# A change to a kernel

A Trainium2 kernel in Tile. Each change is traced through the code before it is run; then its result is given, and at the end why.

## The inputs

From the reference program:

~~~python
D_MODEL = 2048
BATCH = 1
SEQ = 256
DEPTH = 1
HGRN_WIDTH = D_MODEL // 2
HGRN_HEAD_DIM = 128
HGRN_HEADS = HGRN_WIDTH // HGRN_HEAD_DIM
HGRN_CHUNK = 64
ATTN_HEAD_DIM = 64
ATTN_HEADS = (D_MODEL // 2) // ATTN_HEAD_DIM
ATTN_KV_HEADS = 4
ATTN_WIDTH = ATTN_HEADS * ATTN_HEAD_DIM
KV_WIDTH = ATTN_KV_HEADS * ATTN_HEAD_DIM
WINDOW = 128
CONV_WIDTH = D_MODEL // 2
CONV_K = 3
N_BUCKETS = 32
MAX_DISTANCE = 128
ALPHA = (2.0 * DEPTH) ** 0.25
BETA = (8.0 * DEPTH) ** -0.25
LN_EPS = 1e-5
RMS_EPS = 1e-6
SPLIT_SIZES = (
    HGRN_WIDTH, HGRN_WIDTH, HGRN_WIDTH, HGRN_WIDTH,
    ATTN_WIDTH, KV_WIDTH, KV_WIDTH, ATTN_WIDTH,
    CONV_WIDTH, CONV_WIDTH, CONV_WIDTH, CONV_WIDTH,
    D_MODEL, D_MODEL, D_MODEL,
)
N_IN = sum(SPLIT_SIZES)
kernel_name = "hybrid_hgrn2_swa_sink_shortconv_gated_merge"
_first_inputs = setup_inputs
_narrow_inputs = setup_inputs
_drawn_inputs = setup_inputs
def setup_inputs(seed: int = 0) -> dict:
    key = jax.random.key(seed)
    ks = jax.random.split(key, 13)
    nrm = jax.random.normal
    f32 = jnp.float32
    return {
        "x": nrm(ks[0], (BATCH, SEQ, D_MODEL), f32),
        "w_in": nrm(ks[1], (DEPTH, D_MODEL, N_IN), f32) * D_MODEL ** -0.5,
        "w_proj_hgrn": nrm(ks[2], (DEPTH, HGRN_WIDTH, D_MODEL), f32) * (HGRN_WIDTH ** -0.5 * BETA),
        "w_proj_attn": nrm(ks[3], (DEPTH, ATTN_WIDTH, D_MODEL), f32) * (ATTN_WIDTH ** -0.5 * BETA),
        "w_proj_conv": nrm(ks[4], (DEPTH, CONV_WIDTH, D_MODEL), f32) * (CONV_WIDTH ** -0.5 * BETA),
        "w_out": nrm(ks[5], (DEPTH, D_MODEL, D_MODEL), f32) * (D_MODEL ** -0.5 * BETA),
        "lb_param": nrm(ks[6], (DEPTH, HGRN_WIDTH), f32) * 0.5,
        "hgrn_norm_g": 1.0 + 0.02 * nrm(ks[7], (DEPTH, HGRN_WIDTH), f32),
        "attn_sinks": nrm(ks[8], (DEPTH, ATTN_HEADS), f32),
        "conv_w": nrm(ks[9], (DEPTH, CONV_K, CONV_WIDTH), f32) * CONV_K ** -0.5,
        "rel_bias": nrm(ks[10], (N_BUCKETS, ATTN_HEADS), f32) * 0.1,
        "ln_g": 1.0 + 0.02 * nrm(ks[11], (DEPTH, D_MODEL), f32),
        "ln_b": 0.02 * nrm(ks[12], (DEPTH, D_MODEL), f32),
    }
def setup_inputs(seed=0):
    import zlib
    import numpy as np
    out = dict(_first_inputs(seed))
    spreads = {}
    factors = {'w_proj_attn': 2.895,
     'hgrn_norm_g': 8.0,
     'attn_sinks': 8.0,
     'rel_bias': 8.0,
     'ln_g': 2.91,
     'ln_b': 2.906}
    for name, (base, spread) in spreads.items():
        noise = np.random.default_rng([zlib.crc32(name.encode()), seed]).standard_normal(out[name].shape)
        drawn = base * np.exp(spread * noise) if base else spread * noise
        out[name] = __import__('jax').numpy.asarray(drawn.astype(out[name].dtype))
    for name, factor in factors.items():
        out[name] = (out[name] * factor).astype(out[name].dtype)
    return out
def setup_inputs(seed=0):
    out = dict(_narrow_inputs(seed))
    wider = {'hgrn_norm_g': 5.31, 'attn_sinks': 3.42, 'ln_g': 3.27, 'ln_b': 3.27}
    for name, times in wider.items():
        mean = out[name].mean()
        out[name] = (mean + times * (out[name] - mean)).astype(out[name].dtype)
    return out
def setup_inputs(seed=0):
    import zlib
    import numpy as np
    out = dict(_drawn_inputs(seed))
    spreads = {}
    factors = {}
    for name, (base, spread) in spreads.items():
        noise = np.random.default_rng([zlib.crc32(name.encode()), seed]).standard_normal(out[name].shape)
        drawn = base * np.exp(spread * noise) if base else spread * noise
        out[name] = __import__('jax').numpy.asarray(drawn.astype(out[name].dtype))
    for name, factor in factors.items():
        out[name] = (out[name] * factor).astype(out[name].dtype)
    return out
~~~

## The kernel

This version passes the check below.

~~~python
import math
from contextlib import ExitStack
import numpy as np
import concourse.bass as bass
import concourse.tile as tile
from concourse import mybir
from concourse.masks import make_identity
F32 = mybir.dt.float32
F32R = mybir.dt.float32r
U8 = mybir.dt.uint8
AF = mybir.ActivationFunctionType
ALU = mybir.AluOpType
AX = mybir.AxisListType
P = 128
T = 256
D = 2048
KT = D // P
NC = 512
HW = 1024
HD = 128
AH = 16
DH = 64
KVH = 4
ALPHA = 2.0 ** 0.25
LN_EPS = 1e-5
RMS_EPS = 1e-6
NEG = -3.0e38
LEVELS = (4, 8, 16)
EYE, NEAR, FAR, MASKS = 0, {1: 128, 2: 192}, 320, 512
BIG = 2.0 ** 64
LN_BIG = 64.0 * math.log(2.0)
HALF = 1024
W2 = 8
WARM = 2
POOL = 512
AI, AG, MA, MB, MC = 0, 2, 4, 8, 12
AQ, AFG, BQ, BG, BK, BV = 0, 4, 8, 12, 16, 17
CB, CC, CX, CG = 18, 22, 26, 30
def hybrid_kernel(ctx, tc, a, out):
    nc = tc.nc
    PSUM = bass.MemoryType.PSUM
    const = ctx.enter_context(tc.tile_pool(name="const", bufs=1))
    rawp = ctx.enter_context(tc.tile_pool(name="rawp", bufs=3))
    hip = ctx.enter_context(tc.tile_pool(name="hip", bufs=4))
    lop = ctx.enter_context(tc.tile_pool(name="lop", bufs=4))
    w8 = ctx.enter_context(tc.tile_pool(name="w8", bufs=12))
    w4 = ctx.enter_context(tc.tile_pool(name="w4", bufs=7))
    sm = ctx.enter_context(tc.tile_pool(name="sm", bufs=4))
    drp = ctx.enter_context(tc.tile_pool(name="drp", bufs=1, space=bass.MemoryType.DRAM))
    accp = ctx.enter_context(tc.tile_pool(name="accp", bufs=4, space=PSUM))
    bgp = ctx.enter_context(tc.tile_pool(name="bgp", bufs=4, space=PSUM))
    def t8(shape, name, dt=F32):
        return w8.tile(shape, dt, tag="w8", name=name)
    def t4(shape, name, dt=F32):
        return w4.tile(shape, dt, tag="w4", name=name)
    def t2(shape, name, dt=F32):
        return w4.tile(shape, dt, tag="w2", name=name, bufs=W2)
    def bank(name):
        return bgp.tile([P, NC], F32, tag="bg", name=name)
    def f32(ap):
        return ap.bitcast(F32)
    xs = [t8([P, 4, 2, T], f"xs{i}", F32R) for i in range(4)]
    def split_to(dst, src):
        nc.scalar.copy(out=dst[:, :, 0], in_=src)
        nc.vector.tensor_sub(out=dst[:, :, 1], in0=src, in1=f32(dst[:, :, 0]))
    def load_x(k0, n):
        xr = t4([P, n, T], f"xr{k0}")
        nc.sync.dma_start(out=xr, in_=a["xT"][:, k0 : k0 + n])
        return xs[k0 // 4][:, k0 % 4 : k0 % 4 + n], xr
    tasks = []
    def pump(n=1):
        while n and tasks:
            try:
                next(tasks[0])
                n -= 1
            except StopIteration:
                tasks.pop(0)
    def load_granule(src):
        raw = rawp.tile([P, 2, HALF], F32, tag="raw", name="raw")
        nc.sync.dma_start(out=raw, in_=src.rearrange("p (s n) -> p s n", s=2))
        return raw
    def split_w(r, hi=None, lo=None):
        hi = hi if hi is not None else hip.tile([P, HALF], F32R, tag="hi", name="hi")
        lo = lo if lo is not None else lop.tile([P, HALF], F32R, tag="lo", name="lo")
        nc.scalar.copy(out=hi, in_=r)
        nc.vector.tensor_sub(out=lo, in0=r, in1=f32(hi))
        return hi, lo
    def first_granule(src, k0, pieces):
        raw = rawp.tile([P, 2 * HALF], F32, tag="raw", name="raw")
        loaded = []
        at = 0
        for n in pieces:
            x = load_x(k0 + at, n)
            c = slice(at * NC, (at + n) * NC)
            nc.sync.dma_start(out=raw[:, c], in_=src[:, c])
            loaded.append((x, c))
            at += n
        halves = []
        for x, c in loaded:
            split_to(*x)
            if c.start % HALF == 0:
                halves.append((hip.tile([P, HALF], F32R, tag="hi", name="hi"), lop.tile([P, HALF], F32R, tag="lo", name="lo")))
            w = slice(c.start % HALF, c.start % HALF + c.stop - c.start)
            split_w(raw[:, c], *[y[:, w] for y in halves[-1]])
        return halves
    def accumulators():
        return [accp.tile([P, NC], F32, tag="acc", name="acc") for _ in range(2)]
    def rows(acc, xk, hi, lo, ts, first, last):
        nc.tensor.matmul(out=acc, lhsT=xk[:, 0, ts], rhs=hi, start=first, stop=False)
        nc.tensor.matmul(out=acc, lhsT=xk[:, 1, ts], rhs=hi, start=False, stop=False)
        nc.tensor.matmul(out=acc, lhsT=xk[:, 0, ts], rhs=lo, start=False, stop=last)
    def columns(acc, xk, hi, lo, first, last):
        if not first:
            nc.tensor.matmul(out=acc[:, :T], lhsT=lo, rhs=xk[:, 0], start=False, stop=False)
        nc.tensor.matmul(out=acc, lhsT=hi, rhs=xk, start=first, stop=last)
        if first:
            nc.tensor.matmul(out=acc[:, :T], lhsT=lo, rhs=xk[:, 0], start=False, stop=False)
    def gemm(src, xs, n, major, first=None):
        acc = accumulators()
        per = HALF // n
        kt = src.shape[0] * 2 * per
        k = 0
        for g in range(src.shape[0]):
            if first:
                halves = first_granule(src[g], k, first[g])
            else:
                raw = load_granule(src[g])
            for s in range(2):
                hi, lo = halves[s] if first else split_w(raw[:, s])
                for j in range(per):
                    xk = xs[k // 4][:, k % 4]
                    for b in range(2):
                        c = slice(b * P, b * P + P)
                        if major == "rows":
                            w = slice(j * n, j * n + n)
                            rows(acc[b][:, :n], xk, hi[:, w], lo[:, w], c, k == 0, k == kt - 1)
                        else:
                            w = slice(j * n + b * P, j * n + b * P + P)
                            columns(acc[b], xk, hi[:, w], lo[:, w], k == 0, k == kt - 1)
                    k += 1
                pump()
        return acc
    def rows512(c, first=None):
        return gemm(a["w_rows"][c], xs, NC, "rows", first)
    def columns256(c):
        return gemm(a["w_cols"][c], xs, T, "columns")
    def total(out, acc, p=slice(0, P)):
        rest = sm.tile([P, T], F32, name="rest", bufs=3)
        nc.scalar.copy(out=rest[p], in_=acc[p, T:])
        nc.vector.tensor_add(out=out, in0=acc[p, :T], in1=rest[p])
    def swish(out, x, scale=1.0):
        nc.scalar.activation(out=out, in_=x, func=AF.Sigmoid)
        nc.vector.scalar_tensor_tensor(out=out, in0=x, scalar=scale, in1=out, op0=ALU.mult, op1=ALU.mult)
    def constants():
        c = {}
        c["ident"] = const.tile([P, P], F32, name="ident")
        make_identity(nc, c["ident"])
        one = t2([P, P], "one")
        nc.vector.memset(one, 1.0)
        c["ones"] = const.tile([P, P], F32R, name="ones")
        nc.vector.tensor_copy(out=c["ones"], in_=one)
        c["mhalf"] = const.tile([P, 8], F32, name="mhalf")
        nc.vector.memset(c["mhalf"], -0.5)
        c["lnw"] = const.tile([P, 1], F32, name="lneps")
        nc.vector.memset(c["lnw"], LN_EPS)
        c["mask"] = const.tile([P, MASKS], U8, name="mask")
        mask = t4([P, MASKS], "maskf")
        nc.sync.dma_start(out=mask, in_=a["mask"])
        nc.vector.tensor_copy(out=c["mask"], in_=mask)
        c["gn"] = const.tile([P, HW], F32, name="gn")
        nc.sync.dma_start(out=c["gn"], in_=a["hgrn_norm_g"].partition_broadcast(P))
        c["cw"] = const.tile([P, 8, 3], F32, name="cw")
        nc.sync.dma_start(out=c["cw"], in_=a["conv_w"])
        c["sink"] = const.tile([P, AH], F32, name="sink")
        nc.sync.dma_start(out=c["sink"], in_=a["attn_sinks"].partition_broadcast(P))
        c["nsink"] = const.tile([P, AH], F32, name="nsink")
        nc.vector.tensor_scalar_mul(c["nsink"], c["sink"], -1.0)
        lbp = sm.tile([P, 8], F32, name="lbp")
        nc.sync.dma_start(out=lbp, in_=a["lb_param"])
        e = sm.tile([P, 8], F32, name="lbe")
        nc.vector.tensor_sub(out=e, in0=lbp, in1=lbp)
        nc.scalar.activation(out=e, in_=e, func=AF.Exp)
        r = sm.tile([P, 8], F32, name="lbr")
        nc.vector.reciprocal(out=r, in_=e)
        nc.vector.tensor_mul(out=e, in0=e, in1=r)
        c["lb"] = const.tile([P, 8], F32, name="lb")
        nc.vector.tensor_sub(out=c["lb"], in0=e, in1=e)
        c["oml"] = const.tile([P, 8], F32, name="oml")
        nc.vector.tensor_scalar(out=c["oml"], in0=c["lb"], scalar1=-1.0, scalar2=1.0,
                                op0=ALU.mult, op1=ALU.add)
        return c
    def load_bias(c):
        rb = sm.tile([32, AH], F32, name="rb")
        nc.gpsimd.dma_start(out=rb, in_=a["rel_bias"])
        oh = t4([32, 384], "oh")
        nc.gpsimd.dma_start(out=oh, in_=a["onehot"])
        neg = t4([AH, 384], "neg")
        nc.gpsimd.dma_start(out=neg, in_=a["negmask"].partition_broadcast(AH))
        ps = bank("bias_ps")
        nc.tensor.matmul(out=ps[:AH, :384], lhsT=rb, rhs=oh, start=True, stop=True)
        nc.vector.tensor_add(out=neg, in0=ps[:AH, :384], in1=neg)
        dr = drp.tile([AH, 384], F32, name="bias_dr")
        nc.gpsimd.dma_start(out=dr, in_=neg)
        c["bias"] = dr
    def transpose_pairs(srcs, name):
        for i in range(0, len(srcs), 2):
            ps = bank(name)
            for j in range(2):
                for t in range(2):
                    o = (2 * j + t) * P
                    nc.tensor.transpose(out=ps[:, o : o + P], in_=srcs[i + j][t], identity=C["ident"])
            yield i, ps.rearrange("p (j t) -> p j t", j=2)
    def rows_out(acc, name, silu=False):
        y = t4([P, 2, NC], name)
        for t in range(2):
            if silu:
                swish(y[:, t], acc[t])
            else:
                nc.scalar.copy(out=y[:, t], in_=acc[t])
        return y
    def forget(hf, u, f, acc):
        for b in range(2):
            total(f[:, b], acc[b])
        nc.scalar.activation(out=f, in_=f, func=AF.Sigmoid)
        for b in range(2):
            h = 4 * hf + 2 * u + b
            nc.vector.tensor_scalar(out=f[:, b], in0=f[:, b], scalar1=C["oml"][:, h : h + 1],
                                    scalar2=C["lb"][:, h : h + 1], op0=ALU.mult, op1=ALU.add)
    def hgrn(hf, fk, q, v, gate):
        f, k = fk[:, 0], fk[:, 1]
        nc.vector.tensor_scalar(out=k, in0=f, scalar1=-1.0, scalar2=1.0, op0=ALU.mult, op1=ALU.add)
        yield
        ps_ = t8([P, 2, 4, T], "PS")
        pre, suf = ps_[:, 0], ps_[:, 1]
        big = t4([P, 4, T], "big")
        nc.vector.tensor_scalar(out=big, in0=f, scalar1=2.0**-32, scalar2=BIG, op0=ALU.is_lt, op1=ALU.mult)
        nc.vector.scalar_tensor_tensor(out=pre, in0=big, scalar=1.0, in1=f, op0=ALU.max, op1=ALU.mult)
        nc.scalar.activation(out=pre, in_=pre, func=AF.Ln)
        yield
        nc.vector.scalar_tensor_tensor(out=pre, in0=big, scalar=-LN_BIG / BIG, in1=pre, op0=ALU.mult, op1=ALU.add)
        nc.gpsimd.memset(suf, 0.0)
        yield
        st = t8([P, 4, 2, P], "st")
        nc.gpsimd.memset(st, 0.0)
        kp = t8([P, 2, 4, T], "kp")
        nc.gpsimd.memset(kp, 0.0)
        def near(e, dst, mask):
            hi, lo = t2([P, 512], "nh", F32R), t2([P, 512], "nl", F32R)
            nc.scalar.copy(out=hi, in_=e)
            nc.vector.tensor_sub(out=lo, in0=e, in1=f32(hi))
            yield
            ps = bank("near")
            nc.tensor.matmul(out=ps, lhsT=C["ones"], rhs=hi, start=True, stop=False)
            nc.tensor.matmul(out=ps, lhsT=C["ones"], rhs=lo, start=False, stop=True)
            r = mask.shape[-1]
            nc.vector.copy_predicated(out=dst, mask=mask, data=ps.rearrange("p (x b r) -> p x b r", x=dst.shape[1], r=r))
        for i in range(2):
            e = t2([P, 2, T], "e")
            nc.vector.tensor_mul(out=e, in0=q[:, 2 * i : 2 * i + 2], in1=k[:, 2 * i : 2 * i + 2])
            yield from near(e.rearrange("p h t -> p (h t)"), st[:, 2 * i : 2 * i + 2].rearrange("p h t (o r) -> p (h t) o r", o=1),
                 C["mask"][:, EYE : EYE + P].rearrange("p (a o r) -> p a o r", a=1, o=1).to_broadcast([P, 4, 1, P]))
            yield
        s01 = None
        for n, h in enumerate((1, 2, 4, 8, 16, 32, 64, 128)):
            nb = T // (2 * h)
            def halves(x, h=h):
                y = x.rearrange("p h t -> p (h t)").rearrange("p (b two r) -> p b two r", two=2, r=h)
                return y[:, :, 0], y[:, :, 1]
            qlo, qup = halves(q)
            klo, kup = halves(k)
            plo, pup = halves(pre)
            slo, sup = halves(suf)
            flo, fup = halves(f)
            qc = t2([P, 4, P], "qc")
            qv = qc.rearrange("p h t -> p (h t)").rearrange("p (b r) -> p b r", r=h)
            kk = kp[:, n % 2]
            if h == 1:
                nc.vector.tensor_mul(out=qv, in0=qup, in1=fup)
                kv = klo
            else:
                eu = t2([P, 512], "eu")
                el = t2([P, 512], "el")
                euv = eu.rearrange("p (b r) -> p b r", r=h)
                elv = el.rearrange("p (b r) -> p b r", r=h)
                nc.scalar.activation(out=euv, in_=pup, func=AF.Exp)
                nc.scalar.activation(out=elv, in_=slo, func=AF.Exp)
                nc.vector.tensor_mul(out=qv, in0=qup, in1=euv)
                kv = elv if h == 2 else halves(kk)[0]
                nc.vector.tensor_mul(out=kv, in0=klo, in1=elv)
            if h < 128:
                nc.vector.tensor_add(out=slo, in0=slo, in1=pup[:, :, h - 1 : h].to_broadcast([P, 4 * nb, h]))
                nc.vector.tensor_add(out=pup, in0=pup, in1=plo[:, :, h - 1 : h].to_broadcast([P, 4 * nb, h]))
            yield
            if h < 128:
                b = 64 // h
                dst = st.rearrange("p h t (b two r) -> p (h t) b two r", two=2, r=h)[:, :, :, 1]
            if h <= 2:
                for j in range(h):
                    e = t2([P, 512], "e")
                    nc.vector.tensor_mul(out=e.rearrange("p (b r) -> p b r", r=h), in0=qv,
                                         in1=kv[:, :, j : j + 1].to_broadcast([P, 4 * nb, h]))
                    yield from near(e, dst, C["mask"][:, NEAR[h] + 64 * j : NEAR[h] + 64 * j + 64]
                         .rearrange("p (a b r) -> p a b r", a=1, r=h).to_broadcast([P, 8, b, h]))
                    yield
                continue
            ps = bank("lev")
            if 32 <= h < 128:
                for hd in range(4):
                    for t in range(2):
                        for i in range(b):
                            s_ = slice(2 * h * i, 2 * h * i + h)
                            o = (2 * hd + t) * h
                            nc.tensor.matmul(out=ps[s_, o : o + h],
                                             lhsT=kk[:, hd, t * P + s_.start : t * P + s_.stop],
                                             rhs=qc[:, hd, t * 64 + i * h : t * 64 + i * h + h], start=True, stop=True)
                for i in range(b):
                    s_ = slice(2 * h * i, 2 * h * i + h)
                    nc.scalar.copy(out=dst[s_, :, i], in_=ps[s_, : 8 * h].rearrange("p (x r) -> p x r", x=8))
            elif h < 128:
                for hd in range(4):
                    for t in range(2):
                        o = (2 * hd + t) * 16
                        for i in range(4):
                            nc.tensor.matmul(out=ps[32 * i : 32 * i + 32, o : o + 16],
                                             lhsT=kk[:, hd, t * P + 32 * i : t * P + 32 * i + 32],
                                             rhs=qc[:, hd, t * 64 + 16 * i : t * 64 + 16 * i + 16],
                                             start=True, stop=True)
                for i in range(4):
                    r_ = slice(32 * i, 32 * i + 32)
                    m = (C["mask"][r_, FAR + 64 * (n - 2) + 16 * i : FAR + 64 * (n - 2) + 16 * i + 16]
                         .rearrange("p (a b r) -> p a b r", a=1, r=h).to_broadcast([32, 8, 16 // h, h]))
                    nc.vector.copy_predicated(out=dst[r_, :, 16 // h * i : 16 // h * (i + 1)], mask=m,
                                              data=ps[r_, : 8 * 16].rearrange("p (x b r) -> p x b r", x=8, r=h))
            else:
                for hd in range(4):
                    nc.tensor.matmul(out=ps[:, hd * P : hd * P + P], lhsT=kk[:, hd, 0:P], rhs=qc[:, hd],
                                     start=True, stop=True)
                s01 = t2([P, 4, P], "s01")
                nc.scalar.copy(out=s01, in_=ps.rearrange("p (h t) -> p h t", h=4))
            yield
        ss = sm.tile([P, 8], F32, name="ss")
        pvs = []
        for t in range(2):
            ps = bank("pv")
            for hd in range(4):
                c = slice(hd * P, hd * P + P)
                if t:
                    nc.tensor.matmul(out=ps[:, c], lhsT=s01[:, hd], rhs=v[:, 0, c], start=True, stop=False)
                nc.tensor.matmul(out=ps[:, c], lhsT=st[:, hd, t], rhs=v[:, t, c], start=(t == 0), stop=True)
            for hd in range(4):
                sq = sm.tile([P, P], F32, name="sq", bufs=1)
                nc.scalar.activation(out=sq, in_=ps[:, hd * P : hd * P + P], func=AF.Square,
                                     accum_out=ss[:, 4 * t + hd : 4 * t + hd + 1])
            pvs.append(ps)
            yield
        nc.vector.tensor_scalar(out=ss, in0=ss, scalar1=1.0 / HD, scalar2=RMS_EPS, op0=ALU.mult, op1=ALU.add)
        rs = sm.tile([P, 8], F32, name="rs")
        nc.gpsimd.tensor_tensor(out=rs, in0=ss, in1=C["mhalf"], op=ALU.pow)
        o = t4([P, 2, NC], "oa")
        for t in range(2):
            for hd in range(4):
                c = slice(hd * P, hd * P + P)
                nc.vector.scalar_tensor_tensor(out=o[:, t, c], in0=pvs[t][:, c], scalar=rs[:, 4 * t + hd : 4 * t + hd + 1],
                                               in1=gate[:, t, c], op0=ALU.mult, op1=ALU.mult)
        yield
        outs["a"].append(t8([P, 4, 2, T], "oa", F32R))
        for i, ps in transpose_pairs([[o[:, t, h * P : h * P + P] for t in range(2)] for h in range(4)], "oaT"):
            split_to(outs["a"][hf][:, i : i + 2], ps)
            yield
    def attn(hf, q, kz, v, gate):
        bias = t8([P, 8, 256], "bias")
        dr = C["bias"]
        nc.gpsimd.dma_start(
            out=bias, in_=bass.AP(dr.tensor, dr.offset + hf * 8 * 384, [[1, P], [384, 8], [1, 256]]))
        bias = bias.rearrange("p (two x) k -> p x two k", two=2)
        yield
        yield
        y = t4([P, 4, T], "yb")
        hh = slice(8 * hf, 8 * hf + 8)
        sink = C["sink"][:, hh].rearrange("p (two x) -> p x two", two=2)
        nsink = C["nsink"][:, hh].rearrange("p (two x) -> p x two", two=2)
        for blk in range(2):
            nk = 128 * (blk + 1)
            for g in range(2):
                xx = slice(2 * g, 2 * g + 2)
                s = t4([P, 2, 2, nk], "s")
                for x in range(2):
                    if x == 0 or blk:
                        ps = bank("sc")
                    o_ = (x * 2 * nk) % NC
                    for i, (m, n) in enumerate(((0, 0), (1, 0), (0, 1))):
                        nc.tensor.matmul(out=ps[:, o_ : o_ + 2 * nk], lhsT=q[:, 2 * g + x, m, blk * P : blk * P + P],
                                         rhs=kz[n][:, hf, :, 0:nk], start=(i == 0), stop=(i == 2))
                    if blk:
                        nc.vector.scalar_tensor_tensor(
                            out=s[:, x], in0=ps.rearrange("p (two k) -> p two k", two=2), scalar=DH**-0.5,
                            in1=bias[:, 2 * g + x, :, nk - 1 :: -1], op0=ALU.mult, op1=ALU.add)
                if not blk:
                    for x in range(2):
                        nc.vector.scalar_tensor_tensor(
                            out=s[:, x], in0=ps[:, x * 256 : x * 256 + 256].rearrange("p (two k) -> p two k", two=2),
                            scalar=DH**-0.5, in1=bias[:, 2 * g + x, :, nk - 1 :: -1], op0=ALU.mult, op1=ALU.add)
                nm = sm.tile([P, 2, 2], F32, name="nm")
                nc.vector.tensor_reduce(out=nm, in_=s, op=ALU.max, axis=AX.X, negate=True)
                nc.vector.tensor_tensor(out=nm, in0=nm, in1=nsink[:, xx], op=ALU.min)
                es = sm.tile([P, 2, 2], F32, name="es")
                nc.vector.tensor_add(out=es, in0=nm, in1=sink[:, xx])
                den = sm.tile([P, 2, 2], F32, name="den")
                nc.scalar.activation(out=es, in_=es, func=AF.Exp)
                for x in range(2):
                    for w in range(2):
                        nc.scalar.activation(out=s[:, x, w], in_=s[:, x, w], func=AF.Exp, bias=nm[:, x, w : w + 1],
                                             accum_out=den[:, x, w : w + 1])
                nc.vector.tensor_add(out=den, in0=den, in1=es)
                nc.vector.reciprocal(out=den, in_=den)
                nc.vector.tensor_mul(out=s, in0=s, in1=den.rearrange("p x (w o) -> p x w o", o=1)
                                     .to_broadcast([P, 2, 2, nk]))
                yield
                yield
                yield
                pT = [t4([P, blk + 1, NC], "pT", F32R) for _ in range(2)]
                for j in range(blk + 1):
                    ps = bank("pT")
                    for x in range(4):
                        nc.tensor.transpose(out=ps[:, x * P : x * P + P], in_=s[:, x // 2, x % 2, j * P : j * P + P],
                                            identity=C["ident"])
                    nc.scalar.copy(out=pT[0][:, j], in_=ps)
                    nc.vector.tensor_sub(out=pT[1][:, j], in0=ps, in1=f32(pT[0][:, j]))
                yield
                yield
                ps = bank("pvb")
                c = slice(hf * P, hf * P + P)
                for j in range(blk + 1):
                    for i, (m, n) in enumerate(((0, 0), (1, 0), (0, 1))):
                        nc.tensor.matmul(out=ps, lhsT=v[m][:, j, c], rhs=pT[n][:, j],
                                         start=(j == 0 and i == 0), stop=(j == blk and i == 2))
                for w in range(2):
                    r = slice(64 * w, 64 * w + 64)
                    q_ = slice(blk * P, blk * P + P)
                    nc.vector.tensor_mul(out=y[r, xx, q_], in0=ps[r].rearrange("p (x two q) -> p x two q", x=2, two=2)[:, :, w],
                                         in1=gate[r, xx, q_])
                yield
        outs["b"].append(t8([P, 4, 2, T], "ob", F32R))
        split_to(outs["b"][hf], y)
    def conv(u):
        acc = columns256(CC + u)
        h = t2([P, 2, T], "hc")
        for b in range(2):
            total(h[:, b], acc[b])
        acc = columns256(CX + u)
        y = t2([P, 2, T], "yc")
        for b in range(2):
            total(y[:, b], acc[b])
        hp = t4([P, 2, T + 2], "hp")
        nc.vector.memset(hp[:, :, 0:2], 0.0)
        nc.vector.tensor_mul(out=hp[:, :, 2:], in0=h, in1=y)
        for b in range(2):
            w = C["cw"][:, 2 * u + b]
            nc.scalar.mul(out=y[:, b], in_=hp[:, b, 0:T], mul=w[:, 0:1])
            for j in (1, 2):
                nc.vector.scalar_tensor_tensor(out=y[:, b], in0=hp[:, b, j : j + T], scalar=w[:, j : j + 1],
                                               in1=y[:, b], op0=ALU.mult, op1=ALU.add)
        acc = columns256(CG + u)
        for b in range(2):
            total(h[:, b], acc[b])
        g = t2([P, 2, T], "gc")
        swish(g, h)
        nc.vector.tensor_mul(out=y, in0=y, in1=g)
        acc = columns256(CB + u)
        for b in range(2):
            total(h[:, b], acc[b])
        nc.vector.tensor_mul(out=y, in0=y, in1=h)
        if u % 2 == 0:
            outs["c"].append(t8([P, 4, 2, T], "oc", F32R))
        split_to(outs["c"][-1][:, 2 * (u % 2) : 2 * (u % 2) + 2], y)
    C = {}
    outs = {"a": [], "b": [], "c": []}
    warm = t2([P, NC], "warm")
    nc.vector.memset(warm, 0.0)
    ps = bank("warm")
    for _ in range(WARM):
        nc.tensor.matmul(out=ps, lhsT=warm[:, :P], rhs=warm, start=True, stop=True)
    first = ((1, 1, 2), (2, 2), (2, 2), (2, 2))
    for hf in range(2):
        v = rows_out(rows512(AI + hf, None if hf else first), "va")
        q = t4([P, 4, T], "qa")
        for u in range(2):
            acc = columns256(AQ + 2 * hf + u)
            qr = t2([P, 2, T], "qr")
            for b in range(2):
                total(qr[:, b], acc[b])
            swish(q[:, 2 * u : 2 * u + 2], qr, HD**-0.5)
        if hf == 0:
            C.update(constants())
        fk = t8([P, 2, 4, T], "fk")
        for u in range(2):
            forget(hf, u, fk[:, 0, 2 * u : 2 * u + 2], columns256(AFG + 2 * hf + u))
        gate = rows_out(rows512(AG + hf), "ga", silu=True)
        nc.gpsimd.tensor_mul(out=gate, in0=gate,
                             in1=C["gn"][:, hf * NC : hf * NC + NC].rearrange("p (o n) -> p o n", o=1)
                             .to_broadcast([P, 2, NC]))
        tasks.append(hgrn(hf, fk, q, v, gate))
    conv(0)
    load_bias(C)
    acc = gemm(a["w_cols"][BV], xs, T, "rows")
    vb = t4([P, 2, 2, KVH * DH], "vb", F32R)
    vb = [vb[:, i] for i in range(2)]
    for t in range(2):
        nc.scalar.copy(out=vb[0][:, t], in_=acc[t][:, 0:T])
        nc.vector.tensor_sub(out=vb[1][:, t], in0=acc[t][:, 0:T], in1=f32(vb[0][:, t]))
    acc = columns256(BK)
    kr = t2([P, 2, T], "kr")
    kz = [t8([P, 2, 2, T], f"kz{i}", F32R) for i in range(2)]
    for b in range(2):
        nc.gpsimd.memset(f32(kz[b]), 0.0)
        total(kr[:, b], acc[b])
    for w in range(2):
        r = slice(64 * w, 64 * w + 64)
        nc.scalar.copy(out=kz[0][r, :, w], in_=kr[r])
        nc.vector.tensor_sub(out=kz[1][r, :, w], in0=kr[r], in1=f32(kz[0][r, :, w]))
    for hf in range(2):
        gate = t4([P, 4, T], "gb")
        for u in range(2):
            acc = columns256(BG + 2 * hf + u)
            gr = t2([P, 2, T], "gr")
            for b in range(2):
                total(gr[:, b], acc[b])
            swish(gate[:, 2 * u : 2 * u + 2], gr)
        q = t8([P, 4, 2, T], "qb", F32R)
        for u in range(2):
            acc = columns256(BQ + 2 * hf + u)
            qr = t2([P, 2, T], "qr")
            for b in range(2):
                total(qr[:, b], acc[b])
            split_to(q[:, 2 * u : 2 * u + 2], qr)
        tasks.append(attn(hf, q, kz, vb, gate))
    for u in range(1, 4):
        conv(u)
    pump(100)
    ms = []
    def turn(m):
        dst = t8([P, 4, 2, T], "m", F32R)
        ms.append(dst)
        yield
        for i, ps in transpose_pairs([[m[:, t, c * P : c * P + P] for t in range(2)] for c in range(4)], "mT"):
            split_to(dst[:, i : i + 2], ps)
            yield
    branches = ((MA, "w_proj_hgrn", "a"), (MB, "w_proj_attn", "b"), (MC, "w_proj_conv", "c"))
    for d in range(4):
        m = t4([P, 2, NC], "merged")
        for n, (mc, wp, br) in enumerate(branches):
            acc = rows512(mc + d)
            sg = t4([P, 2, NC], "sg")
            for t in range(2):
                nc.scalar.activation(out=sg[:, t], in_=acc[t], func=AF.Sigmoid)
            acc = gemm(a[wp][d], outs[br], NC, "rows")
            for t in range(2):
                if n:
                    nc.vector.tensor_mul(out=sg[:, t], in0=acc[t], in1=sg[:, t])
                    nc.vector.tensor_add(out=m[:, t], in0=m[:, t], in1=sg[:, t])
                else:
                    nc.vector.tensor_mul(out=m[:, t], in0=acc[t], in1=sg[:, t])
        tasks.append(turn(m))
    xr = [t8([P, D], f"xres{t}") for t in range(2)]
    z = xr
    for t in range(2):
        nc.scalar.dma_start(out=xr[t], in_=a["x"][t * P : t * P + P])
    lg, lb = t8([P, D], "lg"), t8([P, D], "lbt")
    nc.scalar.dma_start(out=lg, in_=a["ln_g"].partition_broadcast(P))
    nc.scalar.dma_start(out=lb, in_=a["ln_b"].partition_broadcast(P))
    stats = [sm.tile([P, 8, 6], F32, name=f"stats{t}", bufs=1) for t in range(2)]
    def residual(t, c, acc):
        nc.vector.scalar_tensor_tensor(out=z[t][:, c], in0=xr[t][:, c], scalar=ALPHA, in1=acc,
                                       op0=ALU.mult, op1=ALU.add)
        for at in range(c.start, c.stop, T):
            nc.vector.bn_stats(out=stats[t][:, at // T], in_=z[t][:, at : at + T])
    def layer_norm(t):
        mv = sm.tile([P, 2], F32, name="mv")
        nc.vector.bn_aggr(out=mv, in_=stats[t])
        neg = sm.tile([P, 1], F32, name="nmean")
        nc.vector.tensor_scalar_mul(neg, mv[:, 0:1], -1.0)
        rstd = sm.tile([P, 1], F32, name="rstd")
        nc.scalar.activation(out=rstd, in_=mv[:, 1:2], func=AF.Sqrt, bias=C["lnw"])
        nc.vector.reciprocal(out=rstd, in_=rstd)
        pools = [slice(0, POOL // 2), slice(POOL // 2, POOL)]
        for c in pools:
            nc.scalar.activation(out=z[t][:, c], in_=z[t][:, c], func=AF.Identity, bias=neg)
            nc.gpsimd.tensor_mul(out=z[t][:, c], in0=z[t][:, c], in1=lg[:, c])
        step = (D - POOL) // 3
        for c in pools[:1] + [slice(at, at + step) for at in range(POOL, D, step)] + pools[1:]:
            y = z[t][:, c]
            if c in pools:
                nc.scalar.mul(out=y, in_=y, mul=rstd)
                nc.gpsimd.tensor_add(out=y, in0=y, in1=lb[:, c])
            else:
                nc.vector.scalar_tensor_tensor(out=y, in0=y, scalar=mv[:, 0:1], in1=lg[:, c],
                                               op0=ALU.subtract, op1=ALU.mult)
                nc.vector.scalar_tensor_tensor(out=y, in0=y, scalar=rstd, in1=lb[:, c], op0=ALU.mult, op1=ALU.add)
            (nc.scalar if c in pools else nc.sync).dma_start(out=out[t * P : t * P + P, c], in_=y)
    for n in range(3):
        acc = gemm(a["w_out"][n], ms, NC, "rows")
        for t in range(2):
            residual(t, slice(n * NC, n * NC + NC), acc[t])
    parts = []
    for g in range(4):
        raw = load_granule(a["w_out"][3, g])
        for s in range(2):
            if g >= 2:
                parts.append(split_w(raw[:, s]))
            else:
                if s == 0:
                    h8, l8 = t8([P, 2, HALF], "h8", F32R), t8([P, 2, HALF], "l8", F32R)
                parts.append(split_w(raw[:, s], h8[:, s], l8[:, s]))
    for t, at, n in ((0, 0, NC), (1, 0, T), (1, T, T)):
        acc = accp.tile([P, NC], F32, tag="acc", name="acc")[:, :n]
        for k in range(KT):
            hi, lo = parts[k // 2]
            w = slice(k % 2 * NC + at, k % 2 * NC + at + n)
            rows(acc, ms[k // 4][:, k % 4], hi[:, w], lo[:, w], slice(t * P, t * P + P), k == 0, k == KT - 1)
        residual(t, slice(3 * NC + at, 3 * NC + at + n), acc)
        if at + n == NC:
            layer_norm(t)
def _weights(w, n):
    k, m = w.shape
    per = 2 * HALF // n
    return np.ascontiguousarray(
        w.reshape(k // (P * per), per, P, m // n, n).transpose(3, 0, 2, 1, 4)
    ).reshape(m // n, k // (P * per), P, 2 * HALF)
def _w_in(w):
    segment = lambda at, width: w[:, at : at + width]
    in_rows = [segment(2048, HW), segment(3072, HW), segment(10752, 3 * D)]
    in_cols = [segment(0, HW), segment(1024, HW), _paired(segment(4096, HW)), _paired(segment(5632, HW)),
               segment(5120, 256), segment(5376, 256), segment(6656, 4 * HW)]
    return (np.concatenate([_weights(x, NC) for x in in_rows]), np.concatenate([_weights(x, T) for x in in_cols]))
def _paired(w):
    k = w.shape[0]
    return w.reshape(k, 2, 2, 4, DH).transpose(0, 1, 3, 2, 4).reshape(k, HW)
def _shape_constants():
    n_buckets, max_distance = 32, 128
    dist = np.arange(128)
    exact = n_buckets // 2
    logd = (np.log(np.maximum(dist, 1).astype(np.float32) / np.float32(exact))
            / np.float32(math.log(max_distance / exact))).astype(np.float32)
    large = exact + (logd * np.float32(n_buckets - exact)).astype(np.int32)
    bucket = np.where(dist < exact, dist, np.minimum(large, n_buckets - 1))
    onehot = np.zeros((32, 384), np.float32)
    negmask = np.full((384,), NEG, np.float32)
    for r in range(128):
        onehot[bucket[r], 127 + r] = 1.0
        negmask[127 + r] = 0.0
    mask = np.zeros((P, MASKS), np.float32)
    mask[:, EYE : EYE + P] = np.eye(P)
    for c in range(64):
        for h in (1, 2):
            for j in range(h):
                mask[2 * h * (c // h) + j, NEAR[h] + 64 * j + c] = 1
        for n, h in enumerate(LEVELS):
            b = c // h
            mask[2 * h * b : 2 * h * b + h, FAR + 64 * n + c] = 1
    return onehot, negmask, mask
def kernel(**inputs):
    import concourse.bacc as bacc
    from concourse.bass_utils import run_bass_kernel_spmd
    i = {k: np.asarray(v) for k, v in inputs.items()}
    onehot, negmask, mask = _shape_constants()
    x = np.ascontiguousarray(i["x"][0])
    w_rows, w_cols = _w_in(i["w_in"][0])
    arrays = {
        "x": x,
        "xT": np.ascontiguousarray(x.T.reshape(KT, P, T).transpose(1, 0, 2)),
        "w_rows": w_rows,
        "w_cols": w_cols,
        "w_proj_hgrn": _weights(i["w_proj_hgrn"][0], NC),
        "w_proj_attn": _weights(_paired(i["w_proj_attn"][0].T).T, NC),
        "w_proj_conv": _weights(i["w_proj_conv"][0], NC),
        "w_out": _weights(i["w_out"][0], NC),
        "lb_param": np.ascontiguousarray(i["lb_param"][0].reshape(8, P).T),
        "hgrn_norm_g": np.ascontiguousarray(i["hgrn_norm_g"][0]),
        "attn_sinks": np.ascontiguousarray(i["attn_sinks"][0]),
        "conv_w": np.ascontiguousarray(i["conv_w"][0].reshape(3, 8, P).transpose(2, 1, 0)),
        "rel_bias": np.ascontiguousarray(i["rel_bias"]),
        "ln_g": np.ascontiguousarray(i["ln_g"][0]),
        "ln_b": np.ascontiguousarray(i["ln_b"][0]),
        "onehot": onehot,
        "negmask": negmask,
        "mask": mask,
    }
    nc = bacc.Bacc("TRN2", target_bir_lowering=False, num_devices=1)
    aps = {
        k: nc.dram_tensor(f"in_{k}", v.shape, mybir.dt.from_np(v.dtype), kind="ExternalInput").ap()
        for k, v in arrays.items()
    }
    out = nc.dram_tensor("out", (T, D), F32, kind="ExternalOutput").ap()
    with tile.TileContext(nc) as tc, ExitStack() as ctx:
        hybrid_kernel(ctx, tc, aps, out)
    r = run_bass_kernel_spmd(nc, [{f"in_{k}": v for k, v in arrays.items()}], core_ids=[0])
    return r.results[0]["out"].reshape(1, T, D)
~~~

## The check

Each version is built for the chip and then run in the instruction-level simulator with its race detector on. The run must end, and the outputs must be finite and agree with the reference within bounds. A version can fail by a data race, a semaphore race, a deadlock, NaN or inf, wrong values, a read of memory that it has not written, or a refusal by the build. The simulator fills memory that was never written with NaN and refuses most reads of bytes that still belong to an earlier tile. Tile gives a tile its slot at its first write; tiles of one tag take their slots in the order in which the code first writes them, while other ready work may be reordered; a deadlock over slots is found when the kernel is built.

## Change 1, to the kernel above

~~~diff
--- before.py
+++ after.py
@@ -33,7 +33,8 @@
 W2 = 8
 WARM = 2
 POOL = 512
-AI, AG, MA, MB, MC = 0, 2, 4, 8, 12
+AI, AG, MA = 0, 2, 4
+PAIRS = (0, 1, 0, 1, 0, 1, 0, 1)
 AQ, AFG, BQ, BG, BK, BV = 0, 4, 8, 12, 16, 17
 CB, CC, CX, CG = 18, 22, 26, 30
 def hybrid_kernel(ctx, tc, a, out):
@@ -44,8 +45,9 @@
     hip = ctx.enter_context(tc.tile_pool(name="hip", bufs=4))
     lop = ctx.enter_context(tc.tile_pool(name="lop", bufs=4))
     w8 = ctx.enter_context(tc.tile_pool(name="w8", bufs=12))
-    w4 = ctx.enter_context(tc.tile_pool(name="w4", bufs=7))
     sm = ctx.enter_context(tc.tile_pool(name="sm", bufs=4))
+    mixers = ctx.enter_context(ExitStack())
+    w4 = mixers.enter_context(tc.tile_pool(name="w4", bufs=7))
     drp = ctx.enter_context(tc.tile_pool(name="drp", bufs=1, space=bass.MemoryType.DRAM))
     accp = ctx.enter_context(tc.tile_pool(name="accp", bufs=4, space=PSUM))
     bgp = ctx.enter_context(tc.tile_pool(name="bgp", bufs=4, space=PSUM))
@@ -469,10 +471,7 @@
         acc = columns256(CB + u)
         for b in range(2):
             total(h[:, b], acc[b])
-        nc.vector.tensor_mul(out=y, in0=y, in1=h)
-        if u % 2 == 0:
-            outs["c"].append(t8([P, 4, 2, T], "oc", F32R))
-        split_to(outs["c"][-1][:, 2 * (u % 2) : 2 * (u % 2) + 2], y)
+        nc.vector.tensor_mul(out=yc[:, 2 * u : 2 * u + 2], in0=y, in1=h)
     C = {}
     outs = {"a": [], "b": [], "c": []}
     warm = t2([P, NC], "warm")
@@ -500,6 +499,7 @@
                              in1=C["gn"][:, hf * NC : hf * NC + NC].rearrange("p (o n) -> p o n", o=1)
                              .to_broadcast([P, 2, NC]))
         tasks.append(hgrn(hf, fk, q, v, gate))
+    yc = t8([P, 8, T], "yc")
     conv(0)
     load_bias(C)
     acc = gemm(a["w_cols"][BV], xs, T, "rows")
@@ -537,30 +537,136 @@
     for u in range(1, 4):
         conv(u)
     pump(100)
+    mixers.close()
+    mgp = ctx.enter_context(tc.tile_pool(name="mgp", bufs=1, reuse_waits="tile"))
     ms = []
     def turn(m):
         dst = t8([P, 4, 2, T], "m", F32R)
         ms.append(dst)
-        yield
         for i, ps in transpose_pairs([[m[:, t, c * P : c * P + P] for t in range(2)] for c in range(4)], "mT"):
             split_to(dst[:, i : i + 2], ps)
             yield
-    branches = ((MA, "w_proj_hgrn", "a"), (MB, "w_proj_attn", "b"), (MC, "w_proj_conv", "c"))
+    pairs = [p for p in range(KT // 2) if PAIRS[p]]
+    sums = []
+    def sums_of_x():
+        n = len(pairs)
+        xr = rawp.tile([P, n, 2, T], F32, tag="raw", name="xr")
+        for i, p in enumerate(pairs):
+            nc.sync.dma_start(out=xr[:, i], in_=a["xT"][:, 2 * p : 2 * p + 2])
+        x11, x21 = xr[:, :, 0, :P], xr[:, :, 0, P:]
+        x12, x22 = xr[:, :, 1, :P], xr[:, :, 1, P:]
+        sx = t8([P, 4, n, P], "sx")
+        nc.vector.tensor_add(out=sx[:, 0], in0=x21, in1=x22)
+        nc.vector.tensor_sub(out=sx[:, 1], in0=sx[:, 0], in1=x11)
+        nc.vector.tensor_sub(out=sx[:, 2], in0=x21, in1=x11)
+        nc.vector.tensor_sub(out=sx[:, 3], in0=x12, in1=sx[:, 1])
+        yield
+        for i in range(0, n, 2):
+            dst = t8([P, 2, 4, 2, P], "sums", F32R)
+            sums.append(dst)
+            for j in range(2):
+                split_to(dst[:, j].rearrange("p s h t -> p s h t"), sx[:, :, i + j])
+            yield
+    def gate_pair(src):
+        p1, p2, p6, p7 = [accp.tile([P, NC], F32, tag="acc", name=f"p{i}") for i in (1, 2, 6, 7)]
+        p5, p3, p4, px = [bgp.tile([P, NC], F32, tag="bg", name=f"p{i}") for i in (5, 3, 4, 8)]
+        begun = set()
+        def product(ps, x, hi, lo, last):
+            begins = id(ps) not in begun
+            begun.add(id(ps))
+            nc.tensor.matmul(out=ps, lhsT=x[0], rhs=hi, start=begins, stop=False)
+            nc.tensor.matmul(out=ps, lhsT=x[1], rhs=hi, start=False, stop=False)
+            nc.tensor.matmul(out=ps, lhsT=x[0], rhs=lo, start=False, stop=last)
+        def block(k, t):
+            return [xs[k // 4][:, k % 4, i, t * P : t * P + P] for i in range(2)]
+        last = KT // 2 - 1
+        final = max(p for p in range(KT // 2) if not PAIRS[p])
+        for p in range(KT // 2):
+            raw = rawp.tile([P, 4, NC], F32, tag="raw", name="raw")
+            nc.sync.dma_start(out=raw, in_=src[p].rearrange("p (s n) -> p s n", s=4))
+            flat = raw.rearrange("p s n -> p (s n)")
+            if not PAIRS[p]:
+                for s in range(2):
+                    hi, lo = split_w(flat[:, s * HALF : s * HALF + HALF])
+                    k = 2 * p + s
+                    for c in (slice(0, NC), slice(NC, HALF)):
+                        second = (c.start == 0) == (s == 0)
+                        for t in (1, 0):
+                            ps = ((p2, p3), (p4, px))[t][second]
+                            product(ps, block(k, t), hi[:, c], lo[:, c], p == final and s == 1 and ps is px)
+                    pump()
+                continue
+            w = t8([P, 4, NC], "w")
+            nc.vector.tensor_sub(out=w[:, 0:2], in0=raw[:, 0:1].to_broadcast([P, 2, NC]), in1=raw[:, 1::2])
+            nc.vector.tensor_sub(out=w[:, 2], in0=raw[:, 3], in1=w[:, 0])
+            nc.vector.tensor_sub(out=w[:, 3], in0=raw[:, 2], in1=w[:, 2])
+            hi, lo = split_w(flat[:, NC : 3 * NC])
+            hi2 = hip.tile([P, HALF], F32R, tag="hi", name="hi")[:, :NC]
+            lo2 = lop.tile([P, HALF], F32R, tag="lo", name="lo")[:, :NC]
+            split_w(flat[:, 3 * NC :], hi2, lo2)
+            if pairs.index(p) % 2:
+                hw, lw = t8([P, 4, NC], "hw", F32R), t8([P, 4, NC], "lw", F32R)
+            else:
+                hw = mgp.tile([P, 4, NC], F32R, tag="hw", name="hw")
+                lw = mgp.tile([P, 4, NC], F32R, tag="lw", name="lw")
+            split_w(w, hw, lw)
+            i = pairs.index(p)
+            sx = [sums[i // 2][:, i % 2, j] for j in range(4)]
+            sx = [[y[:, 0], y[:, 1]] for y in sx]
+            k = 2 * p
+            end = p == last
+            product(p1, block(k, 0), hi[:, :NC], lo[:, :NC], end)
+            product(p2, block(k + 1, 0), hi[:, NC:], lo[:, NC:], end)
+            pump()
+            product(p6, sx[1], hw[:, 2], lw[:, 2], end)
+            product(p7, sx[2], hw[:, 1], lw[:, 1], end)
+            product(p5, sx[0], hw[:, 0], lw[:, 0], end)
+            product(p3, sx[3], hi2, lo2, end)
+            product(p4, block(k + 1, 1), hw[:, 3], lw[:, 3], end)
+            pump()
+        sg = [mgp.tile([P, 2, NC], F32, tag="sg", name="sg", bufs=2) for _ in range(2)]
+        u = mgp.tile([P, NC], F32, tag="u", name="u")
+        one = mgp.tile([P, NC], F32, tag="one", name="one")
+        nc.scalar.copy(out=one, in_=p1)
+        nc.vector.tensor_add(out=sg[0][:, 0], in0=p2, in1=one)
+        nc.vector.tensor_add(out=u, in0=p6, in1=one)
+        nc.vector.tensor_add(out=sg[0][:, 1], in0=p7, in1=u)
+        nc.vector.tensor_add(out=sg[1][:, 0], in0=p5, in1=u)
+        nc.vector.tensor_add(out=sg[1][:, 1], in0=p5, in1=sg[0][:, 1])
+        nc.vector.tensor_add(out=sg[1][:, 1], in0=px, in1=sg[1][:, 1])
+        nc.vector.tensor_add(out=sg[1][:, 0], in0=p3, in1=sg[1][:, 0])
+        nc.vector.tensor_add(out=sg[0][:, 1], in0=p4, in1=sg[0][:, 1])
+        for y in sg:
+            nc.scalar.activation(out=y, in_=y, func=AF.Sigmoid)
+        return sg
+    merged = [mgp.tile([P, 2, NC], F32, tag="merged", name="merged", bufs=4) for _ in range(4)]
+    tasks.append(sums_of_x())
     for d in range(4):
-        m = t4([P, 2, NC], "merged")
-        for n, (mc, wp, br) in enumerate(branches):
-            acc = rows512(mc + d)
-            sg = t4([P, 2, NC], "sg")
-            for t in range(2):
-                nc.scalar.activation(out=sg[:, t], in_=acc[t], func=AF.Sigmoid)
-            acc = gemm(a[wp][d], outs[br], NC, "rows")
-            for t in range(2):
-                if n:
-                    nc.vector.tensor_mul(out=sg[:, t], in0=acc[t], in1=sg[:, t])
-                    nc.vector.tensor_add(out=m[:, t], in0=m[:, t], in1=sg[:, t])
-                else:
-                    nc.vector.tensor_mul(out=m[:, t], in0=acc[t], in1=sg[:, t])
-        tasks.append(turn(m))
+        acc = rows512(MA + d)
+        sg = mgp.tile([P, 2, NC], F32, tag="sg", name="sg", bufs=2)
+        for t in range(2):
+            nc.scalar.activation(out=sg[:, t], in_=acc[t], func=AF.Sigmoid)
+        acc = gemm(a["w_proj_hgrn"][d], outs["a"], NC, "rows")
+        for t in range(2):
+            nc.vector.tensor_mul(out=merged[d][:, t], in0=acc[t], in1=sg[:, t])
+    pump(100)
+    for n, (wp, br) in enumerate((("w_proj_attn", "b"), ("w_proj_conv", "c"))):
+        for half in range(2):
+            sg = gate_pair(a["w_gate"][2 * n + half])
+            if br == "c" and not half:
+                for i in range(2):
+                    outs["c"].append(t8([P, 4, 2, T], "oc", F32R))
+                    split_to(outs["c"][i], yc[:, 4 * i : 4 * i + 4])
+            if br == "c" and half:
+                tasks.extend(turn(merged[d]) for d in range(2))
+            for j in range(2):
+                d = 2 * half + j
+                acc = gemm(a[wp][d], outs[br], NC, "rows")
+                for t in range(2):
+                    nc.vector.tensor_mul(out=sg[j][:, t], in0=acc[t], in1=sg[j][:, t])
+                    nc.vector.tensor_add(out=merged[d][:, t], in0=merged[d][:, t], in1=sg[j][:, t])
+                if br == "c" and half:
+                    tasks.append(turn(merged[d]))
     xr = [t8([P, D], f"xres{t}") for t in range(2)]
     z = xr
     for t in range(2):
@@ -628,10 +734,16 @@
     ).reshape(m // n, k // (P * per), P, 2 * HALF)
 def _w_in(w):
     segment = lambda at, width: w[:, at : at + width]
-    in_rows = [segment(2048, HW), segment(3072, HW), segment(10752, 3 * D)]
+    in_rows = [segment(2048, HW), segment(3072, HW), segment(10752, D)]
     in_cols = [segment(0, HW), segment(1024, HW), _paired(segment(4096, HW)), _paired(segment(5632, HW)),
                segment(5120, 256), segment(5376, 256), segment(6656, 4 * HW)]
-    return (np.concatenate([_weights(x, NC) for x in in_rows]), np.concatenate([_weights(x, T) for x in in_cols]))
+    return (np.concatenate([_weights(x, NC) for x in in_rows]), np.concatenate([_weights(x, T) for x in in_cols]),
+            _quads(segment(10752 + D, 2 * D)))
+def _quads(w):
+    k, m = w.shape
+    blocks = w.reshape(k // (2 * P), 2, P, m // (2 * NC), 2, NC).transpose(3, 0, 1, 4, 2, 5)
+    order = [blocks[:, :, i, j] for i, j in ((0, 1), (0, 0), (1, 0), (1, 1))]
+    return np.ascontiguousarray(np.stack(order, 3)).reshape(m // (2 * NC), k // (2 * P), P, 4 * NC)
 def _paired(w):
     k = w.shape[0]
     return w.reshape(k, 2, 2, 4, DH).transpose(0, 1, 3, 2, 4).reshape(k, HW)
@@ -664,12 +776,13 @@
     i = {k: np.asarray(v) for k, v in inputs.items()}
     onehot, negmask, mask = _shape_constants()
     x = np.ascontiguousarray(i["x"][0])
-    w_rows, w_cols = _w_in(i["w_in"][0])
+    w_rows, w_cols, w_gate = _w_in(i["w_in"][0])
     arrays = {
         "x": x,
         "xT": np.ascontiguousarray(x.T.reshape(KT, P, T).transpose(1, 0, 2)),
         "w_rows": w_rows,
         "w_cols": w_cols,
+        "w_gate": w_gate,
         "w_proj_hgrn": _weights(i["w_proj_hgrn"][0], NC),
         "w_proj_attn": _weights(_paired(i["w_proj_attn"][0].T).T, NC),
         "w_proj_conv": _weights(i["w_proj_conv"][0], NC),
~~~

### Trace

1. Hunks in order.
- Constants: `MB`, `MC` go and `PAIRS` arrives.
- Pools: `sm` moves ahead of `w4`, and `w4` sits in an inner `mixers` stack.
- `conv` writes one `yc` tile (tag w8) instead of two `oc` tiles.
- `mixers.close()` and a new pool `mgp` with tags hw, lw, sg, u, one, merged.
- `turn` loses its first yield.
- `sums_of_x` uses tags raw and w8.
- `gate_pair` uses four acc and four bg banks, plus hi, lo, w8 and mgp tiles.
- The merge loop is reordered.
- Host side: `w_rows` is shorter, and `_quads` makes `w_gate`.

2. Host layout. `_quads` gives blocks[mm, kk, i, j, P, NC], stacked as (0,1),(0,0),(1,0),(1,1). So `raw[:,0..3]` holds B12, B11, B21, B22. Width 4096 gives 4 outer groups and k gives 8 pairs: shape (4, 8, 128, 2048). The segment starts at 10752 + D, so groups 0–1 are the attention gate and 2–3 the conv gate, matching `2 * n + half`. `MA + d` covers w_rows 4..7, which is `segment(10752, D)` after two chunks each of AI and AG.

3. Is the seven-product algebra right? On the x side, sx0 = A21+A22, sx1 = sx0−A11, sx2 = A21−A11 and sx3 = A12−sx1. On the w side, w0 = B12−B11, w1 = B12−B22, w2 = B22−w0 and w3 = B21−w2. Both factors of p7 are negated, so the product stands. w3 is negated relative to the textbook form, so p4 is added.
- C11 = p1+p2.
- u = p1+p6, and C21 = u+p7+p4.
- C12 = u+p5+p3.
- C22 = p5+(u+p7)+px. It reads `sg[0][:, 1]` before `in0=p4` is added, in program order, so it gets u+p7 as needed.

The operands agree: `hi` is flat[NC:3NC] = B11, B21 for p1 and p2, and `hi2` is B22 for p3.

4. Unpaired steps p = 0, 2, 4, 6. s=0, c at 0 is B12: second is True. s=0, c at NC is B11: False. s=1, c at 0 is B21: False. s=1, c at NC is B22: True. Targets p2/p3 for t=0 and p4/px for t=1 are C11, C12, C21, C22. Each of these banks reaches only its own output above, so adding whole products into p2, p3 and p4 is sound.

5. Accumulation flags. First trip p=0 starts px, p3, p4, p2; p=1 starts p1, p6, p7, p5. `begun` gives each one start. Each tile is [P, 512] fp32, a whole 2 KiB bank, so no start clears another group's bits. The last trip p=7 is paired and stops seven groups; px stops once, at p=6, s=1, second, t=1. On evacuation each vector add takes one PSUM operand, because p1 is copied to `one` first; the Trainium skill's PSUM page allows at most one such tensor input.

6. All 8 banks are held inside `gate_pair`, which calls `pump()`. Could a pumped `turn` want a ninth? `sums_of_x` uses no bank and is drained by `pump(100)` before the first call. The first `turn` tasks are put in after the fourth `gate_pair` returns (`if br == "c" and half`), so every pump inside finds an empty list. The acc tiles of the projection gemms are read by the multiplies issued ahead of the next gate, and those free them.

7. w8 slots (12). Before the merge, `yc` is first written where `oc` was, at the end of conv(0), and conv(2) adds none.
- At the merge: xs 4, oa 2, ob 2, yc 1 = 9. sx makes 10 and two sums tiles make 12, exactly full; sx then frees.
- First gate: oa is spent, leaving xs 4, ob 2, yc 1, sums 2 = 9. `w` makes 10, and at odd index hw and lw make 12. The next `w` follows a `w` already consumed by its split. Index 3's hw, lw wait for index 1's matmuls, which come earlier.
- Conv gates: ob is spent, 7 plus oc 2 = 9; yc goes, 8, then 3 transient = 11.
- Tail: oc 2, m 3, xres 2, lg, lbt = 9; m3 makes 10, h8 and l8 12.

No slot waits on a later instruction.

8. Space. w4 held 7·4096 + 8·2048 = 45056 bytes. mgp holds hw 8192 + lw 8192 + sg 2·4096 + u 2048 + one 2048 + merged 4·4096 = 45056. Equal. w4 is the last SBUF pool opened, so closing it early leaves no SBUF pool above; the later ones are DRAM and PSUM. Within-tag sizes: sx 4·4·128·4 = 8192, sums 2·4·2·128·4 = 8192, yc 8·256·4 = 8192, xr 4·2·256·4 = 8192 in raw. All fit.

9. Is any w4 tile used after the close? Users of t4/t2 are load_x, constants, rows_out, hgrn, attn, conv. Remaining tasks: pumps after the first hgrn is queued number about 136 up to the end of conv(3), and the yields of two hgrn and two attn tasks total about 120, so `pump(100)` leaves nothing. The merge and tail use mgp, w8, sm, raw, hi, lo, const and the acc and bg banks. What `reuse_waits="tile"` does inside the builder is not printed; its name concerns waits for the prior tiles at those addresses. Nothing shown contradicts Tile tracking them.

10. mgp depth. sg has 2 buffers; both tiles of a gate are consumed by their gemm's multiplies before the next gate writes. hw/lw (1 buffer) serve indices 0 and 2, with index 2 waiting on index 0's matmuls. merged has 4 tiles in 4 buffers.

11. Who writes first? `yc` gets columns 2u..2u+2 for u = 0..3 before both `oc` splits, and 4i..4i+4 is the old pairing. `sums` is filled in the first MA gemm's pumps. merged[0..1] are complete after the first conv half, before `turn` reads them. ms order: four pumps in the j=0 gemm finish turns 0 and 1, the j=1 gemm finishes turn 2. Turn 3 runs in the first two pumps of w_out, after k = 1 and 3, before `ms[3]` at k = 12.

12. Operands. `raw[:, 1::2]` has two blocks, matching the broadcast [P, 2, NC]. All new vector inputs start at partition 0, and no new GpSimd op touches PSUM. The f32r operands are written by the same copy-and-subtract split, and the subtractions remain fp32, so rounding growth from the sums is modest.

13. Weighing: algebra, banks, slots and bytes all close. The riskiest new access is mgp's reuse of w4 memory, held by Tile's release tracking after `pump(100)` and `mixers.close()`. Next is the bank-full `gate_pair`, closed by adding `turn` only after the last call. The forecast is a pass, with doubt left on the unseen pool option.

Verdict before the run: it passes the check (chance of passing: 82 in 100).

### Result

The version passed the check. It also gave the right result on a Trainium2 chip.

## Why change 1 passed

A near version read memory that it had not written, or went out of bounds:

~~~text
RuntimeError: Attempt to read data for sbuf tensor m_7972 (id: 1194) accessed memory that's potentially conflicting with
  - hw_7625 (line 55, 
~~~

From that version to this one:

~~~diff
--- before.py
+++ after.py
@@ -544,5 +544,4 @@
         dst = t8([P, 4, 2, T], "m", F32R)
         ms.append(dst)
-        yield
         for i, ps in transpose_pairs([[m[:, t, c * P : c * P + P] for t in range(2)] for c in range(4)], "mT"):
             split_to(dst[:, i : i + 2], ps)
@@ -659,4 +658,6 @@
                     outs["c"].append(t8([P, 4, 2, T], "oc", F32R))
                     split_to(outs["c"][i], yc[:, 4 * i : 4 * i + 4])
+            if br == "c" and half:
+                tasks.extend(turn(merged[d]) for d in range(2))
             for j in range(2):
                 d = 2 * half + j
@@ -666,7 +667,4 @@
                     nc.vector.tensor_add(out=merged[d][:, t], in0=merged[d][:, t], in1=sg[j][:, t])
                 if br == "c" and half:
-                    if not j:
-                        for e in range(2):
-                            tasks.append(turn(merged[e]))
                     tasks.append(turn(merged[d]))
     xr = [t8([P, D], f"xres{t}") for t in range(2)]
~~~

The easiest place to break is the order of `turn` against the first `w_out` gemm. `columns`/`rows` calls are traced in code order, so a `w_out` matmul on `ms[3]` must be written after the `split_to` that fills that tile.

Each `w_proj_conv` gemm calls `pump()` 4 times, a `w_out` gemm 8 times, once per two k. Without the leading yield a turn needs 2 pumps. Turns 0 and 1, put in before the j=0 gemm, use its 4 pumps. Turn 2 finishes in the j=1 gemm. Turn 3 finishes after k=1 and k=3, well before k=12 reads `ms[3]`.

In the near version each turn needs 3 pumps, and turns 0 to 2 are queued only after the j=0 gemm. The j=1 gemm's 4 pumps finish turn 0 and make turn 1's tile. In `w_out`, turn 1 takes pumps 1–2 and turn 2 pumps 3–5. Pump 6, after k=11, only runs `ms.append(dst)` and the yield for turn 3. Then k=12 reads a tile not yet written. That fits the message: a read of an `m` tile whose bytes still conflict with `hw`, also a w8 tile. That this tile is turn 3's is likely; the message does not say which. The rule, written before read, comes from the code and the message.

The trace in hindsight. The forecast was right. Step 11 decided it: its pump count (turns 0 and 1 in the j=0 gemm, turn 2 in j=1, turn 3 after k=1 and 3) recounts exactly and closes the near version's fault, though step 13 ranked other risks above it. Step 9's list, "Users of t4/t2 are load_x, constants, rows_out, hgrn, attn, conv", is incomplete: `load_bias` and the top-level code use them too, all before `mixers.close()`. Its 136 pumps recount; the "about 120" yields are 116. Step 9 left `reuse_waits="tile"` to an unprinted builder; the pass settles that it builds and reads correctly here, and the byte sums of step 8 and the slot sums of step 7 held, except step 7's last: `h8, l8 = t8(...)` runs for both g = 0 and g = 1, so it makes four tiles, not two. The limit is still met, because `oc` is spent by then: m 4, xres 2, lg and lbt make 8, and the four make 12.

To carry over. When generator tasks that fill tiles are pumped inside the gemms, count pumps against yields up to the first matmul that reads each tile; a list entry appended before a yield exists without having been written.
